# A change to a kernel

A Trainium2 kernel in raw Bass. Each change is traced through the code before it is run; then its result is given, and at the end why.

## The inputs

From the reference program:

~~~python
D_MODEL = 1024
BATCH = 1
SEQ = 256
DEPTH = 2
N_MEM = 256
EPS = 1e-6
NEG = -1e30
NSA_HEAD_DIM = 64
NSA_HEADS = (D_MODEL // 2) // NSA_HEAD_DIM
NSA_KV_GROUPS = 2
NSA_Q_WIDTH = NSA_HEADS * NSA_HEAD_DIM
NSA_KV_WIDTH = NSA_KV_GROUPS * NSA_HEAD_DIM
L_CMP = 32
D_CMP = 16
CMP_HIDDEN = 2 * NSA_HEAD_DIM
L_SLC = 64
N_SLC_SEL = 16
WINDOW = 512
Q_BLOCK = 128
FORCE_BONUS = 1.0e3
SGU_WIDTH = D_MODEL // 4
SGU_GROUPS = 4
SGU_CHUNK = 128
POOL_WIDTH = D_MODEL // 4
POOL_WINDOWS = (2, 4, 8, 16)
N_BRANCH = 3
IN_SPLITS = (NSA_Q_WIDTH, 6 * NSA_KV_WIDTH, 3 * NSA_HEADS, 2 * SGU_WIDTH, POOL_WIDTH, N_BRANCH * D_MODEL)
IN_WIDTH = NSA_Q_WIDTH + 6 * NSA_KV_WIDTH + 3 * NSA_HEADS + 2 * SGU_WIDTH + POOL_WIDTH + N_BRANCH * D_MODEL
XA_HEADS = 4
XA_HEAD_DIM = 128
XA_WIDTH = XA_HEADS * XA_HEAD_DIM
PEER_HEADS = 8
PEER_KEYS = 128
PEER_EXPERTS = PEER_KEYS * PEER_KEYS
PEER_QDIM = 128
PEER_TOPK = 16
PEER_BLOCK = 128
kernel_name = "hybrid_nsa_sgu_pool_peer_block"
~~~

The reference program's inputs, by name, type and shape:

~~~text
x: float32 [1, 256, 1024]
mem: float32 [1, 256, 1024]
mix_norm: float32 [2, 1024]
w_in: float32 [2, 1024, 5144]
nsa_q_norm: float32 [2, 64]
nsa_k_norm: float32 [2, 3, 64]
cmp_pe: float32 [2, 2, 32, 64]
cmp_w1: float32 [2, 2, 32, 64, 128]
cmp_w2: float32 [2, 2, 128, 64]
sgu_ln_g: float32 [2, 256]
sgu_ln_b: float32 [2, 256]
sgu_w: float32 [2, 4, 128, 128]
sgu_b: float32 [2, 4, 128]
pool_w: float32 [2, 4, 64, 64]
pool_scale: float32 [2, 256]
lift_a: float32 [2, 512, 1024]
lift_b: float32 [2, 256, 1024]
lift_c: float32 [2, 256, 1024]
w_out: float32 [2, 1024, 1024]
xa_norm: float32 [2, 1024]
mem_norm: float32 [2, 1024]
xa_wq: float32 [2, 1024, 512]
xa_wk: float32 [2, 1024, 512]
xa_wv: float32 [2, 1024, 512]
xa_q_norm: float32 [2, 128]
xa_k_norm: float32 [2, 128]
xa_wo: float32 [2, 512, 1024]
ffn_norm: float32 [2, 1024]
peer_wq: float32 [2, 1024, 1024]
peer_keys1: float32 [2, 128, 64]
peer_keys2: float32 [2, 128, 64]
peer_u: float32 [2, 16384, 1024]
peer_v: float32 [2, 16384, 1024]
~~~

## The kernel

This version passes the check below. Parts that the changes do not touch are left out, as marked.

~~~python
from contextlib import ExitStack
import numpy as np
import concourse.bass as bass
from concourse import mybir
F32 = mybir.dt.float32
F32R = mybir.dt.float32r
BF16 = mybir.dt.bfloat16
U32 = mybir.dt.uint32
ALU = mybir.AluOpType
ACT = mybir.ActivationFunctionType
AX = mybir.AxisListType
P = 128
DEPTH, D, S, MEM = 2, 1024, 256, 256
EPS, NEG = 1e-6, -1e30
HEADS, DK, KVG = 8, 64, 2
PAIRS = HEADS // 2
L_CMP, D_CMP, CMP_HID = 32, 16, 128
N_CMP = (S - L_CMP) // D_CMP + 1
NP_ = 16
SGU_W, SGU_G, POOL_W = 256, 4, 256
WINDOWS = (2, 4, 8, 16)
XH, XD = 4, 128
PH, KEYS, TOPK = 8, 128, 16
T = S // P
# ... lines 25 to 30 stand in the diff
HELD = RAW * PER_CHUNK
BLOCKS = (["mem_k", "mem_v", "z_q", "z_kv0", "z_kv1", "z_sgu"] + [f"z_m{i}" for i in range(6)]
          + ["lift_b0", "lift_c0", "lift_a0", "lift_b1", "lift_c1", "lift_a1"]
          + ["out0", "out1", "xq", "xo0", "xo1", "pq0", "pq1"])
DEPTH_OF = {"lift_a": 4, "lift_b": 2, "lift_c": 2, "xo": 4}
ROWS = dict(mem_k=("mem", 0), mem_v=("mem", 0), lift_a=("br", 0), lift_b=("br", 4), lift_c=("br", 6), out=("mg", 0),
            xq=("xa", 0), xo=("xo", 0), pq=("fu", 0))
SECOND = ("mi", "mix", "mg", "fu")
def pieces_of(block):
    return DEPTH_OF.get(block.rstrip("01"), KD)
ORDER = [(b, k) for b in BLOCKS for k in range(pieces_of(b))]
_at = ORDER.index(("out0", 0))
# ... lines 43 to 54 stand in the diff
USES = [(f"mem_T{i}", i) for i in range(4)] + [(f"mix_T{i}", i) for i in range(4)]
USES += [("mk_T0", 0), ("mk_T1", 1), ("zg_p", 2), ("raw_T0", 0), ("raw_T1", 1), ("kn_T0", 2), ("kn_T1", 3),
         ("q_T0", 0), ("q_T1", 1), ("hid_p", 3), ("zg", 3), ("hid", 2), ("pool_d0", 0), ("pool_d1", 1), ("cmp_k", 2), ("cmp_v", 3),
# ... lines 58 to 60 left out
for _u in range(len(UNITS)):
    USES += [(f"p_T{_u}", 2)]
    if _u + 2 < len(UNITS):
        USES += [(f"s{_u + 2}", _u % 2)]
    if _u % PAIRS == 0:
        USES += [(f"o{_u // PAIRS}", 3)]
# ... lines 67 to 76 stand in the diff
G_TOK = 8
G_STEPS = S // G_TOK
HALF = KEYS // 2
LOAD_AT, MEM_AT = HALF + 4, (HALF + 20, HALF + 28, HALF + 36, HALF + 44)
PARTS = 3
EXP_AT, SLOTS_AT = 56, 60
assert 2 * G_STEPS == HALF
# ... lines 84 to 97 stand in the diff
_o = 0
for _name, _size in OWN:
    OFF[_name] = _o
# ... lines 101 to 106 left out
class Signal:
    def __init__(self, sem, per, primed=0):
        self.sem, self.per, self.primed, self.sent = sem, per, primed, 0
    def value(self, layer, k):
        return layer * self.per + (k + self.primed)
def trunk(nc, x, mem, stream, cols, parb, parr, lnrow, zgw, consts, pm, tril, out):
    ctx = ExitStack()
    with ctx:
        def sb(name, shape, dt=F32):
            return ctx.enter_context(nc.sbuf_tensor(name, shape, dt))
        def sem(name):
            return ctx.enter_context(nc.semaphore(name))
        raw = sb("raw", [P, RAW, PER_CHUNK, COL])
        w_hi = sb("w_hi", [P, SLOTS, COL], F32R)
        w_lo = sb("w_lo", [P, SLOTS, COL], F32R)
        X = sb("X", [P, T, D])
        h_rows = sb("h_rows", [P, KD, 2, S], F32R)
        h_hi, h_lo = h_rows[:, :, 0, :], h_rows[:, :, 1, :]
        big = sb("big", [P, BIG])
        eg = sb("eg", [P, 2, 2, S], F32R)
        cst = sb("cst", [P, K_END])
        col = sb("col", [P, C_END])
# ... lines 129 to 136 left out
        st = sb("st", [P, 98])
        tblw = cst[:, K_END - 1:K_END]
        def region(name, size, *dims):
            v = big[:, OFF[name]:OFF[name] + size]
            if not dims:
                return v
# ... lines 143 to 149 stand in the diff
        gates = region("gates", T * 3072, T, 3072)
        ng = region("ng", T * 24, T, 24)
        rawd = region("rawd", T * 512, T, 4, 2, DK)
        knd = region("knd", T * 512, T, 2, KVG, 2, DK)
        blk = region("blk", 1024, 2, 16, 2, 16)
        w1 = region("w1", 4096, 2, 16, 128)
        w2 = region("w2", 128, 2, DK)
        pe = region("pe", 32, 2, 16)
        kTm = region("kTm", 2 * 4 * S, 2, KVG, 2, S)
        qT = region("qT", PAIRS * S, PAIRS, S)
# ... lines 160 to 166 stand in the diff
        dT = region("dT", 512, 2, S)
        yT = region("yT", 512, 2, S)
# ... lines 169 to 176 left out
        merged = region("merged", T * D, T, D)
        pqT = region("pqT", PH * S, PH, S)
# ... lines 179 to 189 left out
        h2_hi = eg[:, :, :, :].rearrange("p a b s -> p (a b) s")
        rout = region("rout", 2048)
# ... lines 192 to 198 stand in the diff
        cmask = cst[:, K_CM:K_CM + 256]
        cneg = cst[:, K_CN:K_CN + 32].rearrange("p (t n) -> p t n", t=2)
        cone = cst[:, K_C1:K_C1 + 32].rearrange("p (t n) -> p t n", t=2)
# ... lines 202 to 207 stand in the diff
        ranks = hot_w0.rearrange("p t c a -> p (t c a)")[:, 0:2 * TOPK * PH].rearrange("p (f j h) -> p f j h", f=2, j=TOPK)
        onehot = rout[:, :].bitcast(BF16).rearrange("p (f j m) -> p f j m", f=2, j=TOPK)
# ... lines 210 to 220 left out
        ssx = st[:, 2:4]
        factors = st[:, 0:4]
        msq = st[:, 94:96]
        ssh = st[:, 4:28]
        coef = st[:, 28:36]
        nmx = st[:, 36:40].rearrange("p (r h) -> p r h", r=2)
        bns = st[:, 40:52].rearrange("p (t s) -> p t s", t=2)
        mvr = st[:, 52:56].rearrange("p (t s) -> p t s", t=2)
# ... lines 229 to 238 stand in the diff
        tv_ps = upper[:, 2 * P:4 * P]
        cia = upper[:, 4 * P:5 * P].bitcast(U32)
# ... lines 241 to 247 left out
        used = sem("used")
        PER = dict(
# ... lines 250 to 256 stand in the diff
            hidrep=1, kc_mean=1, kc_sqrt=1, kcd_ready=1,
# ... lines 258 to 265 stand in the diff
            acc_free0=sum(v == 0 for v in PARITY.values()), acc_free1=sum(v == 1 for v in PARITY.values()))
        PRIMED = dict(layer_free=2, u_out=4, g_out=2, acc_free0=1, acc_free1=1)
        sig = {n: Signal(sem(n), per, PRIMED.get(n, 0)) for n, per in PER.items()}
# ... lines 269 to 281 left out
        def bank(name):
            return aux[:, turn[name][0], :]
        class Engine:
# ... lines 285 to 288 left out
            def wait(self, name, k=None):
                s = sig[name]
                self.e.wait_ge(s.sem, self.value(s, s.per if k is None else k))
            def wait_filled(self, use):
                b, j = turn[use]
                self.e.wait_ge(filled[b].sem, self.value(filled[b], j + 1))
            def wait_drained(self, use):
                b, j = turn[use]
                self.e.wait_ge(drained[b].sem, self.value(drained[b], j + 1))
            def wait_bank_free(self, use):
                b, j = turn[use]
                self.e.wait_ge(drained[b].sem, self.value(drained[b], j))
            def wait_block(self, block):
                i = BLOCKS.index(block)
                s = sig[f"acc_free{i % 2}"]
                self.e.wait_ge(s.sem, self.value(s, i // 2 + 1))
            def wait_pieces(self, n):
                self.e.wait_ge(used, self.layer * PIECES + (SLOTS + n))
            def settle(self):
                self.e.sem_inc(settled, 1)
            def step(self, ins, name=None, drains=None, block=None):
                if drains is not None:
                    b, j = turn[drains]
                    ins.then_inc(drained[b].sem, 1)
                    drained[b].sent += 1
                    self.wait_drained(drains)
                elif block is not None:
                    s = sig[f"acc_free{BLOCKS.index(block) % 2}"]
                    ins.then_inc(s.sem, 1)
                    s.sent += 1
                    self.wait_block(block)
                elif name is not None:
                    s = sig[name]
                    ins.then_inc(s.sem, 1)
                    s.sent += 1
                    self.e.wait_ge(s.sem, self.value(s, s.sent))
                else:
                    self.n += 1
                    ins.then_inc(self.own, 1)
                    self.e.wait_ge(self.own, self.n)
# ... lines 329 to 331 left out
        block = ctx.enter_context(nc.Block())
# ... lines 333 to 365 left out
        def _(act):
# ... lines 367 to 378 left out
            act.dma_start(cst[:], consts).then_inc(const_in, 16)
            act.dma_start(col[:], cols[0:1].rearrange("o p c -> p (o c)")).then_inc(sig["mem_in"].sem, 16)
            act.dma_start(X[:], x.rearrange("(t p) d -> p t d", p=P)).then_inc(x_in, 16)
            def hi_piece(k, turn_value, free_value):
                act.wait_ge(chunk_in[(k // PER_CHUNK) % RAW], turn_value)
                act.wait_ge(used, free_value)
                nc.scalar.activation(w_hi[:, k % SLOTS, :], raw[:, (k // PER_CHUNK) % RAW, k % PER_CHUNK, :],
                                     ACT.Copy).then_inc(hi_ready, 1)
# ... lines 387 to 391 left out
            with act.Fori(0, DEPTH) as layer:
# ... lines 393 to 397 left out
                def hi(n, late=False):
                    for _ in range(n):
                        k = done[0]
                        hi_piece(k, layer * TURNS + (k // PER_TURN + 1) * 16, layer * PIECES + (k + 1))
                        done[0] += 1
                        for m in range(5):
                            if done[0] == LAST[f"z_m{m}"] + SLOTS:
                                due.append(m)
                                if not late:
                                    read_gates(due.pop())
                def read_gates(m):
                    b = f"z_m{m}"
                    a.wait_pieces(LAST[b])
# ... lines 411 to 413 left out
                def hi_T(name, k0, nk, gain=1.0):
                    a.wait_filled(name)
                    src = bank(name).rearrange("p (k t) -> p k t", t=S)
                    for k in range(nk):
                        scale = gain if isinstance(gain, float) else col[:, gain + k:gain + k + 1]
                        a.step(nc.scalar.activation(rows_of(name[:2], k0)[0][:, k0 + k, :], src[:, k, :], ACT.Copy,
                                                    scale=scale), "hi_T" if k == nk - 1 else None)
                def half_squares(n):
                    for t in range(T):
# ... lines 423 to 430 stand in the diff
                    a.wait("layer_free", t - 1)
                    if t == 0:
                        act.wait_ge(x_in, 16)
# ... lines 434 to 440 stand in the diff
                                  src[bass.ds(layer, 1)].rearrange("o p c -> p (o c)")).then_inc(params, 16)
                    hi(1)
                act.dma_start(lnr, lnrow[bass.ds(layer, 1)].broadcast_to((P, 512))).then_inc(params, 16)
# ... lines 444 to 461 left out
                a.wait_pieces(LAST["z_sgu"])
                for t in range(T):
                    a.step(nc.scalar.activation(sg[:, t, :], acc[:, PARITY["z_sgu"] * 2 + t, :], ACT.Gelu_apprx_tanh),
                           block="z_sgu" if t == T - 1 else None)
                a.wait_filled("zg_p")
                a.step(nc.scalar.activation(zg_parts, bank("zg_p")[:, 0:S], ACT.Copy), drains="zg_p")
# ... lines 468 to 471 left out
                a.step(nc.scalar.activation(hid_parts, bank("hid_p")[:, 0:CMP_HID], ACT.Copy), drains="hid_p")
                a.wait_filled("hid")
                a.step(nc.scalar.activation(hidT[:, :, :, 0:N_CMP], bank("hid")[:, 0:64].rearrange(
                    "p (c g n) -> p c g n", c=2, g=2)[:, :, :, 0:N_CMP], ACT.Gelu_apprx_tanh), drains="hid")
                a.wait_filled("zg")
                a.step(nc.scalar.activation(ng, bank("zg")[:, 0:48].rearrange("p (t c) -> p t c", t=T), ACT.Tanh,
                                            scale=0.5),
                       drains="zg")
# ... lines 480 to 484 left out
                for u, (t, br, j) in enumerate(UNITS):
                    w = P * (t + 1)
                    a.wait("s_ready", u + 1)
                    for h in range(2):
                        a.step(nc.scalar.activation(sring[:, u % 2, h, 0:w], sring[:, u % 2, h, 0:w], ACT.Exp,
                                                    bias=nmx[:, u % 2, h:h + 1],
# ... lines 491 to 497 left out
                    if u == len(UNITS) - 1:
                        a.wait_pieces(LAST["z_m5"] - 2)
# ... lines 500 to 512 left out
                for n in range(2):
                    for i in (2 * n, 2 * n + 1):
                        hi_T(f"xa_T{i}", 2 * i, 2, C_XA + 2 * i)
                    if n == 1:
                        hi(2)
# ... lines 518 to 547 stand in the diff
                    if n == 1:
                        hi(2)
# ... lines 550 to 556 stand in the diff
                    hi(1)
                for i in range(2, 4):
# ... lines 559 to 563 left out
                def key_rows(i, key):
                    at = slice(key, key + 1) if isinstance(i, int) else bass.ds(i * 4 + key, 1)
# ... lines 566 to 574 left out
                def key_hi(i, key):
                    if key >= 2:
                        act.wait_ge(used, layer * PIECES + i * 8 + (SLOTS + PROJ + U_PIECES + 2 * (key - 1)))
                    nc.scalar.activation(eg[:, key % 2, 0, :], key_rows(i, key), ACT.Copy).then_inc(sig["eg_hi"].sem, 1)
# ... lines 579 to 638 left out
        def _(pe_):
            pe_.sem_inc(used, SLOTS)
# ... lines 641 to 650 left out
            first = Engine(pe_, 0)
# ... lines 652 to 654 left out
            with pe_.Fori(0, DEPTH) as layer:
# ... lines 656 to 658 left out
                def fill(ins, use):
                    b, _ = turn[use]
                    ins.then_inc(filled[b].sem, 1)
                    filled[b].sent += 1
                def transposes(use, sources, waited=False):
                    if not waited:
                        e.wait_bank_free(use)
                    at = 0
                    for src in sources:
                        rows = src.shape[0]
                        ins = pe_.transpose(bank(use)[:, at:at + rows], src, ident[0:rows, 0:rows])
                        at += rows
                    fill(ins, use)
# ... lines 672 to 675 left out
                def rows_there(tag, kt):
                    if (tag, kt // 2) not in waited:
                        waited.add((tag, kt // 2))
                        if (tag, kt) == ("br", 6):
                            e.wait("yrows_ready")
                        else:
                            e.wait_drained(f"{tag}_T{kt // 2}")
                def query_piece(at, slot, r_hi, r_lo, first, last):
                    for h in range(4):
                        dst = acc[:, at + h // 2, (h % 2) * S:(h % 2 + 1) * S]
                        wk = slice(h * P, (h + 1) * P)
                        pe_.matmul(dst, w_hi[:, slot, wk], r_hi, start=first and h % 2 == 0, stop=False, skip_group_check=True)
# ... lines 688 to 693 stand in the diff
                        first, last = done[0] == FIRST[b], done[0] == LAST[b] - 1
                        if first:
                            i = BLOCKS.index(b)
                            s = sig[f"acc_free{i % 2}"]
                            pe_.wait_ge(s.sem, s.value(layer, i // 2))
# ... lines 699 to 710 stand in the diff
                            pe_.matmul(dst, r_hi[:, kt, ts], w_lo[:, slot, :], start=False, stop=False)
                            ins = pe_.matmul(dst, r_lo[:, kt, ts], w_hi[:, slot, :], start=False, stop=last)
                        ins.then_inc(used, 1)
                        done[0] += 1
# ... lines 715 to 717 left out
                e.wait("xn_ready", 1)
# ... lines 719 to 819 left out
                for u, (t, br, j) in enumerate(UNITS):
# ... lines 821 to 832 left out
                    for h in range(2):
                        for c in range(t + 1):
                            at = (2 * j + h) * DK
# ... lines 836 to 852 left out
                for n in range(2):
                    e.wait("merged_ready", n + 1)
                    rows_T([f"mg_T{i}" for i in (2 * n, 2 * n + 1)], merged, 4 * n)
                    take((8, 10)[n])
# ... lines 857 to 869 stand in the diff
                    for h in range(2):
                        ins = pe_.matmul(bank(f"xs{u}")[:, h * MEM:(h + 1) * MEM], xqT[:, 2 * j + h, t * P:(t + 1) * P],
# ... lines 872 to 912 stand in the diff
                    take((4, 7)[n])
                e.wait("xn_ready", 2)
                rows_T([f"ff_T{i}" for i in range(4)], xn)
                take(7)
                def key_in(r, kt):
                    q, wk = r // 2, kt % 4
                    wh = w_hi[:, r % SLOTS, wk * P:(wk + 1) * P]
                    dst = acc[:, (q + 2) % 4, 0:S]
# ... lines 921 to 924 left out
                def key_both(r, kt):
                    q, wk = r // 2, kt % 4
                    bank_of, at = (q + 2) % 4, slice(wk * P, (wk + 1) * P)
# ... lines 928 to 934 left out
                def first_keys(k0, n=2):
                    for r in range(2 * k0, 2 * (k0 + n)):
# ... lines 937 to 939 left out
                        for k in range(4):
                            kt = (r % 2) * 4 + k
# ... lines 942 to 947 left out
                for t in range(T):
                    if t:
                        first_keys(2)
                    for i in range(2):
                        for f in range(2):
                            e.wait_bank_free(f"ps{t}_{2 * i + f}")
# ... lines 954 to 960 left out
                def weights_step(i, s, half, done=0):
                    pe_.wait_ge(sig["g_out"].sem, layer * (2 * G_STEPS) + i * 2 + (half * G_STEPS + done + s + 1))
                    pe_.wait_ge(sig["hot_b_made"].sem, layer * (2 * G_STEPS) + i * 2 + (half * G_STEPS + done + s + 1))
                    pe_.wait_ge(sig["hot_w_made"].sem, layer * (2 * G_STEPS) + i * 2 + (half * G_STEPS + done + s + 1))
# ... lines 965 to 1024 left out
        def _(dve):
# ... lines 1026 to 1054 left out
            with dve.Fori(0, DEPTH) as layer:
                d = Engine(dve, layer, dve_step)
                hiT = [0]
                def stt(o, i0, s, i1, op0, op1):
                    return V.scalar_tensor_tensor(out=o, in0=i0, scalar=s, in1=i1, op0=op0, op1=op1)
                def lo_T(name, k0, nk, gain=1.0, src=None):
                    hiT[0] += 1
                    d.wait("hi_T", hiT[0])
                    r_hi, r_lo = rows_of(name[:2], k0)
                    if src is None:
                        src = bank(name).rearrange("p (k t) -> p k t", t=S)
                    for k in range(nk):
                        dst, hi = r_lo[:, k0 + k, :], r_hi[:, k0 + k, :].bitcast(F32)
                        g = gain if isinstance(gain, float) else col[:, gain + k:gain + k + 1]
                        ins = stt(dst, src[:, k, :], g, hi, ALU.mult, ALU.subtract)
                        if k < nk - 1:
                            d.step(ins)
                        elif name in turn:
                            d.step(ins, drains=name)
                        else:
                            d.step(ins, name)
                def mean(v, n, name):
                    d.step(V.tensor_scalar(v, v, 1.0 / n, EPS, ALU.mult, ALU.add), name)
# ... lines 1078 to 1081 left out
                def read_block(b, dsts, scale=None):
                    d.wait_pieces(LAST[b])
# ... lines 1084 to 1089 left out
                d.wait("x_sq", 1)
                d.step(V.tensor_copy(ssm, msq))
                mean(ssx, D, "x_mean")
                d.wait("x_sqrt", 1)
# ... lines 1094 to 1120 left out
                zkf = zkv.rearrange("p t c d -> p t (c d)")
                read_block("z_q", [(t, 0, COL, zq[:, t, :]) for t in range(T)])
                read_block("z_kv0", [(t, 0, COL, zkf[:, t, 0:COL]) for t in range(T)])
# ... lines 1124 to 1130 stand in the diff
                zqh = zq.rearrange("p t (h c) -> p (t h) c", c=DK)
                tq = tmp.rearrange("p t (h c) -> p (t h) c", c=DK)
                d.step(V.tensor_tensor(tq, zqh, zqh, ALU.mult))
# ... lines 1134 to 1144 left out
                for c in range(2):
# ... lines 1146 to 1148 left out
                    for lh in range(2):
                        for r in range(2):
# ... lines 1151 to 1155 left out
                            if lh and r:
                                d.step(ins, drains=use)
# ... lines 1158 to 1160 left out
                dve.sem_inc(sig["blk_ready"].sem, 1)
# ... lines 1162 to 1174 left out
                for br in range(2):
# ... lines 1176 to 1178 left out
                    for h in range(2):
                        ps = slice(h * DK, (h + 1) * DK)
                        ins = V.tensor_scalar(kTm[ps, br, :, h, :], v[ps], col[ps, C_KN + 1 + br:C_KN + 2 + br], None, ALU.mult)
                        if h:
                            d.step(ins, drains=use)
# ... lines 1184 to 1281 left out
                for u, (t, br, j) in enumerate(UNITS):
# ... lines 1283 to 1293 left out
                    if u == 1:
                        d.wait_filled("pc_T")
                        d.step(V.tensor_copy(pcT, bank("pc_T")[:, 0:256].rearrange("p (t s) -> p t s", t=2)), drains="pc_T")
# ... lines 1297 to 1306 left out
                def gate(branch, n, first):
                    b = f"lift_{'abc'[branch]}{n}"
                    d.wait_pieces(LAST[b])
                    gs = slice(branch * D + n * COL, branch * D + (n + 1) * COL)
                    cs = slice(n * COL, (n + 1) * COL)
                    for t in range(T):
                        dst = merged[:, t, cs] if first else tmp[:, t, :]
                        d.step(stt(dst, gates[:, t, gs], 1.0, acc[:, PARITY[b] * 2 + t, :], ALU.add, ALU.mult),
                               block=b if t else None)
# ... lines 1316 to 1330 left out
                def add_block(b, n):
                    d.wait_pieces(LAST[b])
# ... lines 1333 to 1335 left out
                def add_rows(block, tag, gain, k):
                    for n in range(2):
                        add_block(f"{block}{n}", n)
                        for i in (2 * n, 2 * n + 1):
# ... lines 1340 to 1390 stand in the diff
                    d.wait_pieces(LAST[b])
                    for i in range(2):
# ... lines 1393 to 1399 left out
                for t in range(T):
                    for i in range(4):
                        use = f"ps{t}_{i}"
                        d.wait_filled(use)
                        d.step(V.tensor_scalar(rs[t][:, 4 * (i // 2):4 * (i // 2) + 4, i % 2, :],
                                               bank(use).rearrange("p (h k) -> p h k", h=4), ssx[:, t:t + 1], None, ALU.mult),
                               drains=use)
# ... lines 1407 to 1558 left out
                for k0, k1 in zip((HALF,) + lo_at, lo_at + (KEYS,)):
# ... lines 1560 to 1564 left out
                    with dve.Fori(k0 // 4, k1 // 4) as i:
# ... lines 1566 to 1569 left out
                        V.tensor_tensor(w_lo[:, SLOTS - 1, :], raw[:, RAW - 1, PER_CHUNK - 1, :],
                                        w_hi[:, SLOTS - 1, :].bitcast(F32), ALU.subtract).then_inc(lo_shared, 1)
# ... lines 1572 to 1581 left out
        for s in filled + drained:
            assert s.sent == s.per, ([f.sent for f in filled], [f.sent for f in drained], n_uses)
def constants():
# ... lines 1585 to 1590 left out
    for t in range(T):
        ok = (end[None, :] <= (t * P + r)[:, None]) & (np.arange(NP_) < N_CMP)[None, :]
        c[:, K_CN + t * NP_:K_CN + (t + 1) * NP_] = np.where(ok, 0.0, NEG)
# ... lines 1594 to 1599 stand in the diff
    for g, w in enumerate(WINDOWS):
        m = np.zeros((S, S), np.float32)
# ... lines 1602 to 1606 left out
def layouts(inp):
# ... lines 1608 to 1610 left out
    for l in range(DEPTH):
# ... lines 1612 to 1618 left out
        for n in range(2):
            parts += [proj(inp[k][l], n) for k in ("lift_b", "lift_c", "lift_a")]
# ... lines 1621 to 1626 stand in the diff
        v = inp["peer_v"][l].reshape(KEYS, KEYS, 2, COL).transpose(0, 2, 1, 3)
        stream[l, PROJ + U_PIECES:] = v.reshape(V_PIECES, P, COL)
# ... lines 1629 to 1637 left out
    w1 = inp["cmp_w1"].reshape(DEPTH, 2, 16, 2, DK, CMP_HID).transpose(0, 3, 4, 1, 2, 5).reshape(DEPTH, P, -1)
# ... lines 1639 to 1666 left out
~~~

## The check

Each version is built for the chip and then run in the instruction-level simulator with its race detector on. The run must end, and the outputs must be finite and agree with the reference within bounds. A version can fail by a data race, a semaphore race, a deadlock, NaN or inf, wrong values, a read of memory that it has not written, or a refusal by the build. The simulator fills memory that was never written with NaN and refuses most reads of bytes that still belong to an earlier tile.

## Change 1, to the kernel above

~~~diff
--- before.py
+++ after.py
@@ -25,6 +25,7 @@
 KD = D // P
 COL = 512
 LOWEST = -3.0e38
+ROOT_SCALE = 6.245058920000258e+18
 PER_CHUNK = 2
 SLOTS = 4
 RAW = 4
@@ -43,12 +44,17 @@
 ORDER[_at:_at + 2 * KD] = [(b, 4 * half + k) for half in range(2) for b in ("out0", "out1") for k in range(4)]
 _at = ORDER.index(("pq1", 0))
 ORDER[_at:_at + KD] = [("pq1", (k + KD // 2) % KD) for k in range(KD)]
+_at = ORDER.index(("xq", 0))
+ORDER[_at:_at + KD] = [("xq", k) for k in (0, 1, 4, 5, 2, 3, 6, 7)]
+_at = ORDER.index(("xo0", 0))
+ORDER[_at:_at + KD] = [(b, 2 * half + k) for half in range(2) for b in ("xo0", "xo1") for k in range(2)]
 PROJ = len(ORDER)
 U_PIECES = V_PIECES = KEYS * 2
 PIECES = PROJ + U_PIECES + V_PIECES
 CHUNKS = PIECES // PER_CHUNK
 LAST = {b: i + 1 for i, (b, _) in enumerate(ORDER)}
 FIRST = {b: i for i, (b, _) in reversed(list(enumerate(ORDER)))}
+XQ_DONE = (ORDER.index(("xq", 3)) + 1, LAST["xq"])
 SHARED = PROJ + U_PIECES + V_PIECES // 2
 PARITY = {b: i % 2 for i, b in enumerate(BLOCKS)}
 assert PROJ % HELD == 0
@@ -67,10 +73,9 @@
     USES += {1: [("pc_T", 2)], 2: [("oc0", 2)], 3: [("oc1", 2)]}.get(_u, [])
 USES += [("br_T2", 0), ("br_T0", 1), ("br_T1", 2)]
 USES += [(f"mg_T{i}", (i + 3) % 4) for i in range(4)] + [(f"xa_T{i}", (i + 3) % 4) for i in range(4)]
-USES += [("xq_T0", 0), ("xq_T1", 1)]
-XUNITS = [(t, j) for t in range(T) for j in range(XH // 2)]
-USES += [(f"xs{u}", u) for u in range(len(XUNITS))] + [(f"xp_T{u}", u) for u in range(len(XUNITS))]
-USES += [("xo_0", 0), ("xo_1", 2), ("xo_T0", 1), ("xo_T1", 3)]
+XUNITS = [(t, j) for j in range(XH // 2) for t in range(T)]
+USES += [("xs0", 0), ("xs1", 1), ("xs2", 2), ("xp_T0", 3), ("xs3", 0), ("xp_T1", 1), ("xo_T0", 3), ("xp_T2", 2), ("xp_T3", 0),
+         ("xo_T1", 1)]
 USES += [(f"{r}_T{i}", (i + 2) % 4) for r in ("fu", "ff") for i in range(4)]
 USES += [(f"ps0_{i}", i) for i in range(4)] + [(f"ps1_{i}", i) for i in range(4)]
 USES += [("slot_T0", 0), ("slot_T1", 1)]
@@ -84,14 +89,15 @@
 C_MIX, C_XA, C_FFN, C_MEM = 0, 8, 16, 24
 C_QN, C_KN, C_XQN, C_XKN, C_PSC, C_SB, C_END = 32, 33, 36, 37, 38, 40, 44
 K_ID, K_IO, K_CM, K_CN, K_C1, K_BM, K_I16, K_ZF = 0, 128, 256, 512, 544, 576, 584, 600
-K_END = K_ZF + 24 + 1
+K_ON = K_ZF + 24
+K_END = K_ON + 2
 OWN = [("memx", T * D), ("xn", T * D), ("mk", T * 512), ("mv", T * 512), ("mkT", XH * MEM), ("zkv", T * 768),
        ("zp", T * POOL_W), ("gates", T * 3072), ("ng", T * 24), ("knd", T * 512), ("KV2", 4 * S), ("blk", 2 * 16 * 32),
        ("w1", 4096), ("w2", 128), ("pe", 32), ("kTm", 2 * 4 * S), ("qT", PAIRS * S), ("ob", T * SGU_W),
        ("vn", T * SGU_W), ("sgw", 512), ("pw", 256), ("keys", 128), ("lnrow", 512), ("zgw", 256), ("zgp", S), ("tril", 128),
        ("pm", 1536), ("tmp", T * 512), ("cmp", 1024)]
 REUSE = {"zq": ("memx", 0), "sg": ("memx", 1024), "rawd": ("mk", 0), "dT": ("mk", 0), "o": ("knd", 0),
-         "junk": ("kTm", 0), "merged": ("w1", 0), "xo": ("gates", 4096), "pqT": ("gates", 2048), "xring": ("gates", 0), "xpT": ("gates", 2048),
+         "junk": ("kTm", 0), "merged": ("w1", 0), "xsquare": ("gates", 4096), "pqT": ("gates", 2048), "xring": ("gates", 0), "xpT": ("gates", 2048),
          "sring": ("KV2", 0), "pT": ("blk", 0), "yT": ("vn", 0), "vblk": ("lnrow", 0),
          "rout": ("merged", 0), "rows1": ("kTm", 0), "topi": ("w1", 2048)}
 OFF = {}
@@ -143,7 +149,7 @@
             names = "abcde"[:len(dims)]
             return v.rearrange(f"p ({' '.join(names)}) -> p {' '.join(names)}", **dict(zip(names[1:], dims[1:])))
         memx, xn, junk = (region(n, T * D, T, D) for n in ("memx", "xn", "junk"))
-        mk, mv, zq, sg, ot, xo, tmp = (region(n, T * 512, T, 512) for n in ("mk", "mv", "zq", "sg", "o", "xo", "tmp"))
+        mk, mv, zq, sg, ot, tmp = (region(n, T * 512, T, 512) for n in ("mk", "mv", "zq", "sg", "o", "tmp"))
         mkT = region("mkT", XH * MEM, XH, MEM)
         zkv = region("zkv", T * 768, T, 6, 128)
         zp = region("zp", T * POOL_W, T, POOL_W)
@@ -160,7 +166,7 @@
         sring = region("sring", 1024, 2, 2, 256)
         pT = region("pT", 1024, 2, 4, 128)
         xring = region("xring", 2048, 4, 2, MEM)
-        xsquare = region("xring", 1024, T, COL)
+        xsquare = region("xsquare", 1024, 2, COL)
         xpT = region("xpT", 2048, 4, 4, P)
         vblk = region("vblk", 512)
         ob, vn = (region(n, T * SGU_W, T, SGU_W) for n in ("ob", "vn"))
@@ -192,7 +198,7 @@
         topi = region("topi", PH * 2 * 16).bitcast(U32)
         def rows_of(tag, kt):
             return (h2_hi, h2_lo) if tag in SECOND and kt < KD // 2 else (h_hi, h_lo)
-        xqt, xqT = zq, region("qT", XH * S, XH, S)
+        xqT = region("qT", XH * S, XH, S)
         experts = big[:, :].rearrange("p (a t) -> p a t", t=S)
         ident = cst[:, K_ID:K_ID + P]
         iota = cst[:, K_IO:K_IO + P]
@@ -202,6 +208,7 @@
         bmask = cst[:, K_BM:K_BM + 8]
         iota16 = cst[:, K_I16:K_I16 + 16]
         zg_fold = cst[:, K_ZF:K_ZF + 24]
+        ones = cst[:, K_ON:K_ON + 1]
         rows1 = region("rows1", 2048)
         rs = [v.rearrange("p (h f k) -> p h f k", h=PH, f=2) for v in (rout, rows1)]
         cand = rout[:, :].rearrange("p (h i j) -> p h i j", h=PH, i=TOPK)
@@ -229,10 +236,12 @@
         xsq = st[:, 90:94]
         ssk = st[:, 56:57]
         cmx = st[:, 58:74]
+        xr, xarg, xtmp = st[:, 4:12], st[:, 12:16], st[:, 16:20]
         xmx = st[:, 58:66].rearrange("p (u h) -> p u h", u=4)
         sums = st[:, 74:90].rearrange("p (r h) -> p r h", r=2)
         acc = ctx.enter_context(nc.psum_tensor("acc", [P, 4, COL], F32))
         aux = ctx.enter_context(nc.psum_tensor("aux", [P, 4, COL], F32))
+        xsums = acc[:, 2:4, 0:2 * T]
         upper = aux[:, 2:4, :].rearrange("p b c -> p (b c)")
         ranks_words, tf_words = upper[:, 0:P].bitcast(U32), upper[:, P:2 * P].bitcast(U32)
         ranks_ps, tf_ps = (upper[:, n * P:(n + 1) * P].bitcast(BF16).rearrange("p (f k h) -> p f k h", f=2, k=TOPK) for n in (0, 1))
@@ -250,7 +259,7 @@
             layer_free=2,
             mem_in=32, params=16 * 6,
             mem_hi=4,
-            x_sq=3, x_mean=3, x_sqrt=3, xn_ready=2,
+            x_sq=3, x_mean=3, x_sqrt=2, xn_ready=2,
             hi_T=26, yrows_ready=1,
             mk_mean=1, mk_sqrt=1, mk_n=1,
             rawd_ready=1, qk_mean=1, qk_sqrt=1, knd_ready=1, qn_ready=1, blk_ready=1,
@@ -258,8 +267,8 @@
             sgw_ready=1, ln_mean=1, ln_sqrt=1, vn_ready=1, ob_ready=1,
             cs_ready=1, cs_exp=1, pc_ready=1,
             s_ready=len(UNITS), p_exp=len(UNITS), o_ready=1, merged_ready=2,
-            xq_rows=1, xq_square=T,
-            xq_mean=1, xq_sqrt=1, xs_ready=len(XUNITS), xo_ready=T,
+            xq_rows=2, xq_square=2, xq_sums=2,
+            xq_sqrt=1, xs_ready=len(XUNITS), xp_scaled=len(XUNITS),
             cv_ready=1, w_exp=1, w_ready=1,
             u_sum=KEYS - HALF, u_out=KEYS, hot_a_made=2 * G_STEPS, hot_b_made=2 * G_STEPS, hot_w_made=2 * G_STEPS, g_full=2 * G_STEPS, g_out=2 * G_STEPS,
             eg_hi=KEYS, eg_ready=KEYS,
@@ -423,8 +432,8 @@
                         a.step(nc.scalar.activation(junk[:, t, 0:COL], X[:, t, n * COL:(n + 1) * COL], ACT.Square,
                                                     accum_out=xsq[:, 2 * n + t:2 * n + t + 1]),
                                "x_sq" if n and t else None)
-                def root(v, mean, done_name, k=1):
-                    a.wait(mean, k)
+                def root(v, mean, done_name):
+                    a.wait(mean, 1)
                     a.step(nc.scalar.activation(v, v, ACT.Sqrt), done_name)
                 for t in range(T):
                     hi(1)
@@ -434,7 +443,7 @@
                     a.step(nc.scalar.activation(junk[:, t, :], X[:, t, :], ACT.Square, accum_out=ssx[:, t:t + 1]),
                            "x_sq" if t else None)
                 hi(2)
-                root(factors, "x_mean", "x_sqrt", 1)
+                root(factors, "x_mean", "x_sqrt")
                 params = sig["params"].sem
                 for name, size, src in (("zgw", 256, zgw), ("w1", 4256, parb), ("sgw", 896, parr)):
                     act.dma_start(big[:, OFF[name]:OFF[name] + size],
@@ -518,30 +527,43 @@
                     a.wait_block(f"out{n}")
                     half_squares(n)
                     hi((3, 2)[n])
-                root(ssx, "x_mean", "x_sqrt", 2)
-                hi(3)
-                for t in range(T):
-                    if t == 0:
-                        a.wait("xq_rows")
-                    else:
-                        a.wait_block("xq")
-                    a.step(nc.scalar.activation(xsquare[:, t, :], xqt[:, t, :], ACT.Square), "xq_square")
-                for t in range(T):
-                    a.wait_filled(f"xq_T{t}")
-                    a.step(nc.scalar.activation(xqT[:, :, t * P:(t + 1) * P], bank(f"xq_T{t}").rearrange("p (h s) -> p h s", h=XH),
-                                                ACT.Copy, scale=col[:, C_XQN:C_XQN + 1]), drains=f"xq_T{t}")
-                root(ssh[:, 0:8], "xq_mean", "xq_sqrt")
-                a.step(nc.scalar.activation(st[:, 96:97], ident[:, 0:1], ACT.Exp))
-                for u, (t, j) in enumerate(XUNITS):
+                a.step(nc.scalar.activation(st[:, 96:97], ident[:, 0:1], ACT.Sqrt))
+                def x_square(j):
+                    a.wait_pieces(XQ_DONE[j])
+                    a.step(nc.scalar.activation(xsquare[:, j, :], acc[:, PARITY["xq"] * 2 + j, :], ACT.Square), "xq_square")
+                def x_exps(u):
+                    t, j = XUNITS[u]
                     a.wait("xs_ready", u + 1)
                     for h in range(2):
                         a.step(nc.scalar.activation(xring[:, u, h, :], bank(f"xs{u}")[:, h * MEM:(h + 1) * MEM],
-                                                    ACT.Exp, scale=ssh[:, 4 * t + 2 * j + h:4 * t + 2 * j + h + 1], bias=xmx[:, u, h:h + 1],
+                                                    ACT.Exp, scale=xr[:, 2 * u + h:2 * u + h + 1], bias=xmx[:, u, h:h + 1],
                                                     accum_out=sums[:, t, 2 * j + h:2 * j + h + 1]),
                                **(dict(drains=f"xs{u}") if h else {}))
-                for i in range(2):
-                    hi_T(f"xo_T{i}", 2 * i, 2)
-                hi(6)
+                def x_probs(u):
+                    use = f"xp_T{u}"
+                    a.wait_filled(use)
+                    a.step(nc.scalar.activation(xpT[:, u], bank(use).rearrange("p (n s) -> p n s", n=4), ACT.Copy), drains=use)
+                x_square(0)
+                hi(2)
+                a.wait("x_mean", 2)
+                a.wait("xq_sums", 1)
+                for t in range(T):
+                    a.step(nc.scalar.activation(xr[:, 2 * t:2 * t + 2], xsums[:, 0, 2 * t:2 * t + 2], ACT.Sqrt, bias=ssx[:, t:t + 1]),
+                           "xq_sqrt" if t else None)
+                a.step(nc.scalar.activation(st[:, 96:97], ident[:, 0:1], ACT.Exp))
+                x_exps(0)
+                x_exps(1)
+                x_square(1)
+                x_probs(0)
+                hi(1)
+                x_probs(1)
+                hi_T("xo_T0", 0, 2)
+                x_exps(2)
+                hi(1)
+                x_exps(3)
+                hi(2)
+                hi_T("xo_T1", 2, 2)
+                hi(3)
                 for n in range(2):
                     for i in (2 * n, 2 * n + 1):
                         hi_T(f"fu_T{i}", 2 * i, 2, C_FFN + 2 * i)
@@ -550,7 +572,8 @@
                     a.wait_block(f"xo{n}")
                     half_squares(n)
                     hi((3, 2)[n])
-                root(ssx, "x_mean", "x_sqrt", 3)
+                a.wait("x_mean", 3)
+                a.step(nc.scalar.activation(ssx, ssx, ACT.Sqrt), "x_sqrt")
                 hi(3)
                 for i in range(2):
                     hi_T(f"ff_T{i}", 2 * i, 2, C_FFN + 2 * i)
@@ -688,6 +711,16 @@
                         pe_.matmul(dst, w_hi[:, slot, wk], r_lo, start=False, stop=False, skip_group_check=True)
                         ins = pe_.matmul(dst, w_lo[:, slot, wk], r_hi, start=False, stop=last, skip_group_check=True)
                     return ins
+                def x_query_piece(at, slot, k0, first, last):
+                    for i in range(2):
+                        r_hi, r_lo = h_hi[:, k0 + i, :], h_lo[:, k0 + i, :]
+                        for h in range(2):
+                            dst = acc[:, at, h * S:(h + 1) * S]
+                            wk = slice((2 * i + h) * P, (2 * i + h + 1) * P)
+                            pe_.matmul(dst, w_hi[:, slot, wk], r_hi, start=first and i == 0 and h == 0, stop=False, skip_group_check=True)
+                            pe_.matmul(dst, w_hi[:, slot, wk], r_lo, start=False, stop=False, skip_group_check=True)
+                            ins = pe_.matmul(dst, w_lo[:, slot, wk], r_hi, start=False, stop=last and i == 1, skip_group_check=True)
+                    return ins
                 def take(n):
                     for _ in range(n):
                         b, k = ORDER[done[0]]
@@ -699,12 +732,14 @@
                         pe_.wait_ge(lo_ready, layer * PIECES + (HELD + done[0] + 1))
                         slot = done[0] % SLOTS
                         tag, row = ROWS.get(b.rstrip("01"), ("mix", 0))
-                        kt = row + k
+                        kt = row + k if tag != "xa" else 2 * (k % 4)
                         rows_there(tag, kt)
                         r_hi, r_lo = rows_of(tag, kt)
-                        if tag == "fu":
+                        if tag == "xa":
+                            ins = x_query_piece(PARITY[b] * 2 + k // 4, slot, 2 * (k % 4), k % 4 == 0, k % 4 == 3)
+                        elif tag == "fu":
                             ins = query_piece(PARITY[b] * 2, slot, r_hi[:, kt, :], r_lo[:, kt, :], first, last)
-                        for t in range(T if tag != "fu" else 0):
+                        for t in range(T if tag not in ("fu", "xa") else 0):
                             dst = acc[:, PARITY[b] * 2 + t, :]
                             ts = slice(t * P, (t + 1) * P)
                             pe_.matmul(dst, r_hi[:, kt, ts], w_hi[:, slot, :], start=first, stop=False)
@@ -857,13 +892,14 @@
                 for n in range(2):
                     e.wait_block(f"out{n}")
                     rows_T([f"xa_T{i}" for i in (2 * n, 2 * n + 1)], X, 4 * n)
-                    take((4, 6)[n])
-                for t in range(T):
-                    if t == 0:
-                        e.wait("xq_rows")
-                    else:
-                        e.wait_block("xq")
-                    transposes(f"xq_T{t}", [xqt[:, t, h * XD:(h + 1) * XD] for h in range(XH)])
+                    take((4, 5)[n])
+                def xsum(j):
+                    e.wait("xq_square", j + 1)
+                    for t in range(T):
+                        for h in range(2):
+                            ins = pe_.matmul(xsums[:, j, 2 * t + h:2 * t + h + 1], xsquare[:, j, h * S + t * P:h * S + (t + 1) * P], ones,
+                                             start=True, stop=True)
+                    ins.then_inc(sig["xq_sums"].sem, 1)
                 def xscores(u):
                     t, j = XUNITS[u]
                     e.wait_bank_free(f"xs{u}")
@@ -872,41 +908,42 @@
                                          mkT[:, 2 * j + h, :], start=True, stop=True)
                     fill(ins, f"xs{u}")
                 def xprobs(u):
-                    e.wait_drained(f"xs{u}")
+                    e.wait("xp_scaled", u + 1)
                     transposes(f"xp_T{u}", [xring[:, u, h, c * P:(c + 1) * P] for h in range(2) for c in range(2)])
                 def xvalues(u):
                     t, j = XUNITS[u]
                     e.wait_drained(f"xp_T{u}")
-                    use = f"xo_{t}"
-                    if j == 0:
+                    use = f"xo_T{j}"
+                    if t == 0:
                         e.wait_bank_free(use)
                     for h in range(2):
                         for c in range(2):
-                            at = (2 * j + h) * XD
-                            ins = pe_.matmul(bank(use)[:, at:at + XD], xpT[:, u, h * 2 + c, :],
-                                             mv[:, c, at:at + XD], start=(c == 0), stop=(c == 1))
-                    if j == 1:
+                            d0 = (2 * j + h) * XD
+                            ins = pe_.matmul(bank(use)[:, h * S + t * P:h * S + (t + 1) * P], mv[:, c, d0:d0 + XD],
+                                             xpT[:, u, h * 2 + c, :], start=(c == 0), stop=(c == 1))
+                    if t == T - 1:
                         fill(ins, use)
+                xsum(0)
+                e.wait("xq_rows", 1)
                 e.wait_block("mem_v")
-                for u in range(len(XUNITS)):
-                    e.wait_drained(f"xq_T{XUNITS[u][0]}")
-                    xscores(u)
+                xscores(0)
+                xscores(1)
+                take(1)
+                e.wait("xq_rows", 2)
+                xscores(2)
                 xprobs(0)
-                for u in range(len(XUNITS)):
-                    if u + 1 < len(XUNITS):
-                        xprobs(u + 1)
-                    xvalues(u)
-                for use in ("xo_T0", "xo_T1"):
-                    e.wait_bank_free(use)
-                for t in range(T):
-                    e.wait("xo_ready", t + 1)
-                    for i, use in enumerate(("xo_T0", "xo_T1")):
-                        for k in range(2):
-                            ins = pe_.transpose(bank(use)[:, (2 * k + t) * P:(2 * k + t + 1) * P],
-                                                xo[:, t, (2 * i + k) * P:(2 * i + k + 1) * P], ident)
-                        if t == T - 1:
-                            fill(ins, use)
-                take(6)
+                xscores(3)
+                xsum(1)
+                xprobs(1)
+                xvalues(0)
+                xvalues(1)
+                take(2)
+                xprobs(2)
+                take(1)
+                xprobs(3)
+                xvalues(2)
+                xvalues(3)
+                take(3)
                 for n in range(2):
                     e.wait_block(f"xo{n}")
                     rows_T([f"fu_T{i}" for i in (2 * n, 2 * n + 1)], X, 4 * n)
@@ -1124,7 +1161,8 @@
                 for i in range(2):
                     d.wait_filled(f"mk_T{i}")
                     d.step(V.tensor_scalar(mkT[:, 2 * i:2 * i + 2, :], bank(f"mk_T{i}").rearrange("p (h m) -> p h m", h=2),
-                                           col[:, C_XKN:C_XKN + 1], None, ALU.mult), drains=f"mk_T{i}")
+                                           col[:, C_XKN:C_XKN + 1], col[:, C_XQN:C_XQN + 1], ALU.mult, ALU.mult),
+                           drains=f"mk_T{i}")
                 for t in range(T):
                     src = zkv[:, t, 0:2, :].rearrange("p c (g d) -> p (c g) d", g=2).unsqueeze(2).broadcast_to((P, 4, 2, DK))
                     d.step(V.tensor_copy(rawd[:, t], src), "rawd_ready" if t else None)
@@ -1340,51 +1378,66 @@
                             lo_T(f"{tag}_T{i}", 2 * i, 2, gain + 2 * i)
                     d.wait("x_sq", k)
                     d.step(V.tensor_tensor(ssx, xsq[:, 0:2], xsq[:, 2:4], ALU.add))
-                    mean(ssx, D, "x_mean")
-                    d.wait("x_sqrt", k)
-                    d.step(V.reciprocal(ssx, ssx))
                 add_rows("out", "xa", C_XA, 2)
-                d.wait_pieces(LAST["xq"])
-                for t in range(T):
-                    d.step(V.tensor_scalar(xqt[:, t, :], acc[:, PARITY["xq"] * 2 + t, :], ssx[:, t:t + 1], None, ALU.mult),
-                           **(dict(block="xq") if t else dict(name="xq_rows")))
-                for t in range(T):
-                    d.wait("xq_square", t + 1)
-                    d.step(V.tensor_reduce(ssh[:, 4 * t:4 * t + 4], xsquare[:, t, :].rearrange("p (h c) -> p h c", c=XD), AX.X, ALU.add))
-                    if t:
-                        mean(ssh[:, 0:8], XD, "xq_mean")
-                d.wait("xq_sqrt")
-                d.step(V.reciprocal(ssh[:, 0:8], ssh[:, 0:8]))
-                d.step(V.tensor_scalar(ssh[:, 0:8], ssh[:, 0:8], XD ** -0.5, None, ALU.mult))
-                def x_scores(u):
+                d.step(V.tensor_scalar(ssx, ssx, XD * EPS / D, XD * EPS * EPS, ALU.mult, ALU.add), "x_mean")
+                def x_queries(j):
+                    d.wait_pieces(XQ_DONE[j])
+                    d.step(V.tensor_copy(xqT[:, 2 * j:2 * j + 2, :],
+                                         acc[:, PARITY["xq"] * 2 + j, :].rearrange("p (h s) -> p h s", h=2)), "xq_rows")
+                def x_top(u):
+                    d.wait_filled(f"xs{u}")
+                    d.step(V.tensor_reduce(xmx[:, u, :], bank(f"xs{u}").rearrange("p (h m) -> p h m", h=2), AX.X, ALU.max, negate=True))
+                def x_bias(u):
+                    d.step(V.tensor_tensor(xmx[:, u, :], xmx[:, u, :], xr[:, 2 * u:2 * u + 2], ALU.mult), "xs_ready")
+                def x_scale(u):
                     t, j = XUNITS[u]
-                    d.wait_filled(f"xs{u}")
-                    m = xmx[:, u, :]
-                    d.step(V.tensor_reduce(m, bank(f"xs{u}").rearrange("p (h m) -> p h m", h=2), AX.X, ALU.max, negate=True))
-                    d.step(V.tensor_tensor(m, m, ssh[:, 4 * t + 2 * j:4 * t + 2 * j + 2], ALU.mult), "xs_ready")
+                    d.wait_drained(f"xs{u}")
+                    d.step(V.reciprocal(coef[:, 2 * u:2 * u + 2], sums[:, t, 2 * j:2 * j + 2]))
+                    for h in range(2):
+                        d.step(V.tensor_scalar(xring[:, u, h, :], xring[:, u, h, :], coef[:, 2 * u + h:2 * u + h + 1], None, ALU.mult),
+                               "xp_scaled" if h else None)
                 def x_probs(u):
                     use = f"xp_T{u}"
                     d.wait_filled(use)
                     d.step(V.tensor_copy(xpT[:, u], bank(use).rearrange("p (n s) -> p n s", n=4)), drains=use)
-                for u in range(3):
-                    x_scores(u)
-                x_probs(0)
-                x_scores(3)
-                for u in range(1, 4):
-                    x_probs(u)
-                for t in range(T):
-                    d.wait_drained(f"xs{2 * t + 1}")
-                    d.step(V.reciprocal(coef[:, 0:4], sums[:, t, 0:4]))
-                    d.wait_filled(f"xo_{t}")
-                    d.step(V.tensor_tensor(xo[:, t, :].rearrange("p (h c) -> p h c", h=4),
-                                           bank(f"xo_{t}").rearrange("p (h c) -> p h c", h=4),
-                                           coef[:, 0:4].unsqueeze(2).broadcast_to((P, 4, XD)), ALU.mult),
-                           drains=f"xo_{t}")
-                    sig["xo_ready"].sent += 1
-                    dve.sem_inc(sig["xo_ready"].sem, 1)
-                for i in range(2):
-                    lo_T(f"xo_T{i}", 2 * i, 2)
+                def inverse_root(y, x, scratch):
+                    d.step(V.tensor_scalar(y.bitcast(U32), x.bitcast(U32), 1, None, ALU.logical_shift_right))
+                    d.step(V.tensor_scalar(y.bitcast(U32), y.bitcast(U32), 0x3FFFFFFF, None, ALU.bitwise_xor))
+                    d.step(V.tensor_scalar(y, y, ROOT_SCALE, None, ALU.mult))
+                    for _ in range(3):
+                        d.step(stt(scratch, y, -0.5, y, ALU.mult, ALU.mult))
+                        d.step(V.tensor_tensor(scratch, scratch, x, ALU.mult))
+                        d.step(stt(y, scratch, 1.5, y, ALU.add, ALU.mult))
+                x_queries(0)
+                d.wait("xq_sqrt")
+                d.step(V.reciprocal(xr[:, 0:4], xr[:, 0:4]))
+                for u in range(2):
+                    x_top(u)
+                    x_bias(u)
+                x_queries(1)
+                x_scale(0)
+                x_scale(1)
+                x_top(2)
+                x_top(3)
+                d.wait("xq_sums", 2)
+                s0 = sig[f"acc_free{PARITY['xq']}"]
+                s0.sent += 1
+                dve.sem_inc(s0.sem, 1)
+                d.step(V.tensor_tensor(xarg.rearrange("p (t h) -> p t h", h=2), xsums[:, 1, :].rearrange("p (t h) -> p t h", h=2),
+                                       ssx.unsqueeze(2).broadcast_to((P, T, 2)), ALU.add))
+                inverse_root(xr[:, 4:8], xarg, xtmp)
+                x_bias(2)
+                x_bias(3)
+                lo_T("xo_T0", 0, 2)
+                x_scale(2)
+                x_probs(2)
+                x_scale(3)
+                x_probs(3)
+                lo_T("xo_T1", 2, 2)
                 add_rows("xo", "fu", C_FFN, 3)
+                mean(ssx, D, "x_mean")
+                d.wait("x_sqrt", 2)
+                d.step(V.reciprocal(ssx, ssx))
                 rows_norm(ssx, X, xn, "xn_ready")
                 def read_queries(n):
                     b = f"pq{n}"
@@ -1594,6 +1647,7 @@
         c[:, K_C1 + t * NP_:K_C1 + (t + 1) * NP_] = ok
     c[:, K_BM:K_BM + HEADS] = (r[:, None] // NP_) == np.arange(HEADS)[None, :]
     c[:, K_I16:K_I16 + TOPK] = np.arange(TOPK)[None, :]
+    c[:, K_ON] = 1.0
     c[:, K_ZF:K_ZF + 24] = (r[:, None] % 32) == np.arange(24)[None, :]
     tril = (r[:, None] <= r[None, :]).astype(np.float32)
     pm = np.zeros((3, len(WINDOWS), S // T, P), np.float32)
@@ -1621,6 +1675,7 @@
         parts += [proj(inp["w_out"][l], n) for n in range(2)] + [proj(inp["xa_wq"][l], 0)]
         parts += [proj(inp["xa_wo"][l], n) for n in range(2)] + [proj(inp["peer_wq"][l], n) for n in range(2)]
         blocks = dict(zip(BLOCKS, parts))
+        blocks["xq"] = inp["xa_wq"][l].reshape(KD // 2, 2, P, 2, 256).transpose(3, 0, 2, 1, 4).reshape(KD, P, COL)
         stream[l, :PROJ] = np.stack([blocks[b][k] for b, k in ORDER])
         u = inp["peer_u"][l].reshape(KEYS, KEYS, 2, 4, P).transpose(0, 2, 4, 3, 1)
         stream[l, PROJ:PROJ + U_PIECES] = u.reshape(U_PIECES, P, COL)
~~~

### Trace

1. The diff in order.
 - ROOT_SCALE is new. ORDER: xq becomes k 0,1,4,5,2,3,6,7, and xo0/xo1 interleave in twos. XQ_DONE is new.
 - USES: aux banks for xs, xp_T and xo_T change, and XUNITS is now j-major.
 - K_ON holds a column of ones. xsquare moves to gates+4096; xo and xqt go.
 - xr, xarg and xtmp sit in st 4:20. xsums is acc banks 2,3, columns 0:4.
 - PER: x_sqrt 2, xq_rows 2, xq_sums 2, xp_scaled 4; xq_mean and xo_ready go.
 - ACT, PE and DVE cross-attention sequences are rewritten. mkT absorbs C_XQN. The xq weight layout changes.

2. Piece counts. Let X be the index of the first xo piece. PE takes `(4, 5)[n]`: the first four are two out1 pieces and xq k0,k1; the next five are k4,k5,k2,k3,k6; take(1) is k7. Afterwards 2+1+3+4+7+7 = 24 = 4+4+8+8. XQ_DONE is (X-2, X).
 Rows: k0 needs kt 0 and k1 kt 2, covered by xa_T0 and xa_T1. k2 needs kt 4 and k3 kt 6, both after xa_T2 and xa_T3. Each piece reads two rows of one pair, so `rows_there` covers both.

3. Query layout. The reshape and transpose give (j,k2,p,i,256), so piece j*4+k2 has columns i*256+h*128 for row block 2*k2+i. `x_query_piece` uses `(2 * i + h) * P` and row k0+i. It matches, and the output is [dim, token]. xq is block 20, parity 0, so bank j. `start` is set only at k%4==0, i=0, h=0; it clears the whole bank, and the h=1 columns then overwrite on clear bits, the idiom the Trainium skill's PSUM page allows. k4 touches bank 1 only after out0 freed both banks.

4. Arithmetic. The reference factor is q/sqrt(sum q² + 128·eps·(sum x²/D + eps)), with 128^-0.5 included. `XD * EPS / D, XD * EPS * EPS` forms that term, and Sqrt takes it as bias. xsquare squares the query before any gain; C_XQN moves into mkT, whose partition is the head dimension. xr[2u+h] for u=0,1 matches xsums[:,0,2t+h]; u=2,3 matches xsums[:,1].
 inverse_root: the XOR gives 0x3FFFFFFF minus x>>1. Multiplying by about 2^62.4 supplies the rest of the usual inverse-root seed, and three Newton steps with -0.5 and 1.5 converge. The Vector page says immediates in raw-bit mode are raw 32-bit patterns. How the builder encodes the Python integer is not printed.

5. Do xsums and xo0 collide in banks 2,3? xo0 is block 21, parity 1, and its acc_free1 wait is already met by out1. Its first piece also calls `rows_there("xo", 0)`, which waits for xo_T0 drained. DVE drains that after reading xsums[:,1] and after `d.wait("xq_sqrt")`, which follows ACT's reads of xsums[:,0]. Both reads precede the overwrite. xsum(0) itself follows `e.wait_block("out1")`.

6. Bank order in aux. Bank 0: xs0, xs3, xp_T3. Bank 1: xs1, xp_T1, xo_T1. Bank 2: xs2, xp_T2. Bank 3: xp_T0, xo_T0. PE issues each bank's uses in that order, each behind `wait_bank_free`. xvalues(0) and xvalues(1) fill xo_T0 once, at t=1.

7. Waits across engines.
 - ACT: square 0, wait sums 1, exps 0,1, square 1, probs 0,1, hi_T xo_T0, exps 2,3.
 - PE: xsum 0 needs square 0; scores 0,1 need xq_rows 1; k7; scores 2; probs 0 needs x_scale(0), which needs exps 0 and queries 1 (k7, already issued). Scores 3 needs xs0 drained. xsum 1 needs square 1. Values 0,1 need ACT's xp drains.
 - DVE: tops 2,3, sums 2, biases 2,3, lo_T xo_T0, scale 2, probs 2, and so on. PE take(2) precedes xprobs(2) and needs xo_T0, already done. No cycle is printed.

8. Weight conversion pace. Old ACT did hi(3)+hi(6)=9; new does 2+1+1+2+3=9. With B pieces converted beforehand, the old hi(3) required B-1 ≤ X, so B ≤ X+1. New: hi(2) needs B-2 ≤ X-1; hi(1) needs B-1 ≤ X; later ones need B ≤ X+2 and B+2 ≤ X+3. All hold. x_square(0) also needs B ≥ X-2; B's exact value and the GpSimd lo schedule behind `lo_ready` are left out.

9. Counts. x_mean sends 1, 2, 3; x_sqrt sends 1 from factors and 2 before xn. acc_free0 for xq is a bare `dve.sem_inc` after `d.wait("xq_sums", 2)`; that implies square 1, and queries 1 was already waited by its step. xo1's first piece waits for exactly that.

10. Is acc bank 0 read by two engines at once? ACT's `x_square(0)` and DVE's `x_queries(0)` both wait only for XQ_DONE[0], and nothing orders them; the j=1 pair is unordered as well. The Trainium skill's PSUM page counts simultaneous ScalarE and VectorE reads of one bank and quadrant as a collision on silicon, with wrong data. The values do not conflict as memory accesses, since neither writes. Whether the simulator's detector flags read against read is not shown.

11. Remaining operands. xo_T layout h*S+t*P equals the "(k t)" view of hi_T. mv as stationary contracts over memory tokens. xo rows 0..3 of h are overwritten after k7, because xo_T0 fills later on PE. xsquare's gates bytes were last read for merged. st 4:20 misses coef (28:36) and xmx (58:66). Ones is loaded with cst, and tblw remains the last column. xring is scaled before the transpose through xp_scaled.

12. Weighing. Arithmetic, layouts, bank turns and printed waits close. The riskiest new access is the xo0 overwrite of xsums, closed by the xo_T0 wait in `rows_there`. The open risk is the unordered double read of acc banks 0 and 1, which would be a bank conflict if detected; next come the unseen lo schedule and the integer immediate. The forecast is a pass, with a bank conflict as the main alternative.

Verdict before the run: it passes the check (chance of passing: 66 in 100).

### Result

The version failed with a data race.

~~~text
PsumBankConflict: PSUM bank conflict (core 0): Activation READ(acc) and the earlier DVE READ(acc) both use PSUM bank 0, partitions 0-31, and nothing orders them: the earlier instruction is DVE instruction #241 and engine Activation is only synchronized with DVE instructions through #238.
Prior Instruction I-7862 : DVE TensorCopy wait:S[used]>=R[DVE_tmp_7859] out=[dt.float32@big_set+24784:[[32768, 128], [1, 512]]] in=[dt.float32@acc_set:[[2048, 128], [1, 512]]]  update:S[xq_rows]++1
Current Instruction I-1394 : ACT Activation wait:S[used]>=R[Activation_tmp_1391] out=[dt.float32@big_set+13312:[[32768, 128], [1, 512]]] in=[dt.float32@acc_set:[[2048, 128], [1, 512]], 0, 1, 0] func=ActivationFunctionType.Square  update:S[xq_square]++1
~~~

## Trying a fix

Step 10 found it: I-7862 is `x_queries(0)`'s copy, DVE #241, and I-1394 is `x_square(0)`; Activation is ordered only behind DVE #238. Both read PSUM bank 0; j=1 repeats this on bank 1. The copy must wait for `xq_square`, since that square needs no later DVE work.

~~~diff
--- before.py
+++ after.py
@@ -1383,4 +1383,5 @@
                 def x_queries(j):
                     d.wait_pieces(XQ_DONE[j])
+                    d.wait("xq_square", j + 1)
                     d.step(V.tensor_copy(xqT[:, 2 * j:2 * j + 2, :],
                                          acc[:, PARITY["xq"] * 2 + j, :].rearrange("p (h s) -> p h s", h=2)), "xq_rows")
~~~

Each copy now follows the completed square of its own bank. `x_square(0)` needs only pieces that DVE has already awaited; `x_square(1)` also needs `x_exps(1)`, whose bias was sent before `x_queries(1)`. So no cycle appears and no count changes. The hidden risks stay: the left-out lo schedule behind `lo_ready`, and the integer immediates of `inverse_root`, which could still give wrong values. A pass is more likely than not. Chance of passing: 77 in 100.

The patched version passed the check.

The run confirms that ordering the DVE copy behind ACT's square ends the fault, and it passes with the `inverse_root` immediates unchanged; the patched version was not run on a chip. The patch cures the fault on both banks, though no run tested the `j=1` wait alone. It gives up the overlap of copy and square. The reverse order, `a.wait("xq_rows", j + 1)` in `x_square`, is another place to mend, untested.

## Why change 1 failed

The deciding rule is from the Trainium skill's PSUM page: two engines may not access one bank and quadrant at the same time, reads against reads included.

Before the change DVE alone read xq from `acc`. ACT squared `xqt` in SBUF after `xq_rows` or `wait_block("xq")`.

A chip would be exposed too whenever the reads overlap: the page measured `PSUM_COLLISION`, mostly with wrong data. The failing version was not run on a chip.

The trace in hindsight. Step 10 found the pair and the page's rule, then left the outcome open: "Whether the simulator's detector flags read against read is not shown." Step 12 kept it as an "open risk" behind a forecast of a pass. Its claim that the "printed waits close" did not hold, since step 10 had found no wait between the two readers. That absence on a bank with a stated collision rule should have decided the forecast. Step 12 also ranked the `xo0` overwrite of `xsums` as the riskiest new access, although step 5 had closed it; the unordered pair of reads was the riskier one.

Step 10 is right about j=1 as well: `x_exps(1)` waits for the signal of `x_bias(1)`, which precedes `x_queries(1)`, so it does not order that copy. The message does not name this second pair; the patched version orders it too.

Step 9's account of the bare increment holds for reuse of the xq banks by xo1, but such a release does nothing to keep the two readers apart. The integer immediate left open in step 4 and the lo schedule left open in step 8 are unchanged in the patched version, which passed.

To carry over. When a change makes ScalarE read a PSUM bank that VectorE also reads, look for a wait that orders one read after the other, either directly or through a chain of waits over other engines. A shared wait on the TensorE producer does not order them, and two simultaneous reads of one bank and quadrant still collide.
